# A change to a kernel

A Trainium2 kernel in raw Bass. Each change is traced through the code before it is run; then its result is given, and at the end why.

## The inputs

From the reference program:

~~~python
D_MODEL = 1024
BATCH = 1
SEQ = 512
DEPTH = 1
MEM_LEN = 256
CONV_WIDTH = D_MODEL // 2
CONV_K = 3
ATT_HEADS = 8
HEAD_DIM = 64
ATT_WIDTH = ATT_HEADS * HEAD_DIM
KV_GROUPS = 2
Q_PER_KV = ATT_HEADS // KV_GROUPS
KV_WIDTH = KV_GROUPS * HEAD_DIM
MIX_WIDTH = CONV_WIDTH + ATT_WIDTH
CMP_BLOCK = 32
CMP_STRIDE = 16
CMP_HIDDEN = 256
SLC_BLOCK = 64
N_SELECT = 16
WINDOW = 512
Q_BLOCK = 128
ROPE_THETA = 10000.0
X_HEADS = 4
X_HEAD_DIM = D_MODEL // X_HEADS
D_FF = -(-8 * D_MODEL // (3 * 256)) * 256
EPS = 1e-6
FORCE = 1e4
W_IN_COLS = 3 * CONV_WIDTH + ATT_WIDTH + 6 * KV_WIDTH + 3 * ATT_HEADS
GRID_W = 64
MEM_TOKENS = 256
MLSTM_HEADS = 4
MLSTM_QK_DIM = 64
MLSTM_V_DIM = 128
MLSTM_CHUNK = 64
MLSTM_CONV = 5
NA_HEADS = 8
NA_HEAD_DIM = 32
NA_WIN_ROWS = 8
NA_WIN_COLS = 16
MEM_HEADS = 4
MEM_HEAD_DIM = 64
N_BRANCH = 3
D_FF_2 = 4 * D_MODEL
MLSTM_QK_W = MLSTM_HEADS * MLSTM_QK_DIM
MLSTM_V_W = MLSTM_HEADS * MLSTM_V_DIM
NA_W = NA_HEADS * NA_HEAD_DIM
def setup_inputs(seed=0):
    out = dict(first_inputs(seed))
    for name, value in second_inputs(seed + 1).items():
        if name != "x":
            out[name + "_2"] = value
    return out
def setup_inputs(seed=0):
    import zlib
    import numpy as np
    out = dict(_drawn_inputs(seed))
    spreads = {}
    factors = {'pe_kc': 4.69,
     'conv_b_2': 8.0,
     'b_igate_2': 40.398,
     'g_mlstm_2': 3.849,
     'g_na_q_2': 8.0,
     'g_na_k_2': 8.0,
     'rpb_2': 48.682,
     'g_mem_2': 8.0,
     'g_mem_q_2': 8.0,
     'g_mem_k_2': 8.0}
    for name, (base, spread) in spreads.items():
        noise = np.random.default_rng([zlib.crc32(name.encode()), seed]).standard_normal(out[name].shape)
        drawn = base * np.exp(spread * noise) if base else spread * noise
        out[name] = __import__('jax').numpy.asarray(drawn.astype(out[name].dtype))
    for name, factor in factors.items():
        out[name] = (out[name] * factor).astype(out[name].dtype)
    return out
~~~

## The kernel

This version passes the check below. Parts that the changes do not touch are left out, as marked.

~~~python
from contextlib import ExitStack
import numpy as np
import concourse.bass as bass
from concourse import mybir
F32 = mybir.dt.float32
F32R = mybir.dt.float32r
I32 = mybir.dt.int32
ALU = mybir.AluOpType
ACT = mybir.ActivationFunctionType
X = mybir.AxisListType.X
P = 128
D, S, MEM = 1024, 512, 256
KT, ST, MT = D // P, S // P, MEM // P
EPS = 1e-6
HD = 64
# ... lines 16 to 27 left out
LOW = 512
# ... lines 29 to 33 left out
LH, LQ, LV = 4, 64, 128
MH, MD = 4, 64
HALVES = (slice(0, 64), slice(64, P))
QUARTERS = tuple(slice(32 * i, 32 * i + 32) for i in range(4))
ATT_ORDER = (0, 3, 1, 2)
# ... lines 39 to 54 left out
class Chunk:
    def __init__(self, group, srcs, kts, cols, split=True):
        self.group, self.srcs, self.kts, self.cols, self.split = group, srcs, kts, cols, split
# ... lines 58 to 62 left out
class Plan:
# ... lines 64 to 72 left out
        bank = self.banks[self.turn % len(self.banks)]
        self.turn += 1
        before = self.bank_owner.get(bank)
# ... lines 76 to 87 left out
    def group(self, name, mode, readers):
        g = self.groups[name] = Group(name, mode, readers)
        return g
    def columns(self, name, w, cols, readers="A", banks=None):
        g = self.group(name, "T", readers)
# ... lines 93 to 99 left out
    def rows(self, name, w, c0, halves, ntok, readers="A", k0=0, kts=8):
        g = self.group(name, "N", readers)
        for half in range(halves):
# ... lines 103 to 105 left out
            for i, part in enumerate(parts):
                r0 = (k0 + part[0]) * P
                src = w[r0:r0 + len(part) * P, c0 + 512 * half:c0 + 512 * half + 512]
# ... lines 109 to 112 left out
def make_plan(a):
# ... lines 114 to 118 left out
    g = p.group("gates", "G", "A")
# ... lines 120 to 122 left out
    for name in ("kc", "vc"):
        g = p.group("cmp_" + name, "C", "A")
# ... lines 125 to 142 left out
    for s, (k0, n) in enumerate(FF_PARTS):
        g = p.group(f"gu{s}", "T", "A")
# ... lines 145 to 157 left out
    g = p.group("if", "I", "A")
# ... lines 159 to 167 left out
    p.columns("gate2", w2, [2576 + b * D + cp * 256 for cp in range(4) for b in range(3)],
              banks={8: (3,), 9: (2,), 10: (0, 1)})
    p.use(0, 1, 2, 3)
    for cp in range(4):
        g = p.group(f"proj2_{cp}", "T", "V")
        cs = slice(cp * 256, cp * 256 + 256)
        c = Chunk(g, [(0, 4, 0, 256, a["w_proj_mlstm_2"][:, cs]), (4, 6, 0, 256, a["w_proj_na_2"][:, cs]),
                      (6, 8, 0, 256, a["w_proj_mem_2"][:, cs])], list(range(8)), 256)
# ... lines 176 to 184 left out
    for c in p.chunks:
        c.home = HOMES.get(c.group.name) if c is c.group.chunks[0] else None
        c.before = None
# ... lines 188 to 199 left out
    def tell(self, ins, sem, n=1):
        self.mark(ins, sem, n)
        self.eng.wait_ge(sem, self.count[sem.name])
# ... lines 203 to 205 left out
    def link(self, ins):
        self.tell(ins, self.chain)
def low_pieces(c):
    return 1 if c.group.mode == "I" else -(-len(c.kts) * c.cols // LOW)
# ... lines 210 to 223 left out
def program(nc, a, out):
# ... lines 225 to 234 left out
    with ExitStack() as ctx:
# ... lines 236 to 239 left out
        h = sb("h", [P, ST, D])
# ... lines 241 to 243 left out
        stage = sb("stage", [P, 2, D])
        qbuf = sb("qbuf", [P, 2, S])
        junk_at = nc.sbuf_base
        junk = sb("junk", [P, D], mybir.dt.bfloat16)
# ... lines 248 to 252 left out
        rms = sb("rms", [P, 64])
# ... lines 254 to 256 left out
        shared = sb("share", [P, 512 + D])
        share, share2 = shared[:, 0:512], shared[:, 512:512 + D]
# ... lines 259 to 278 left out
        kxT, vx = at("kxT", 69696, [P, KT, MEM]), at("vx", 61504, [P, MT, D])
# ... lines 280 to 282 left out
        ynat = at("ynat", 32832, [P, ST, D])
# ... lines 284 to 289 left out
        mem_nat = at("mem_nat", 61504, [P, MT, D])
# ... lines 291 to 313 left out
        gnat = [at("gain_natural", 49216, [P, D]), shared[:, 0:D]]
# ... lines 315 to 327 left out
        mem_nat2 = at("mem_nat2", 61504, [P, MT, D])
# ... lines 329 to 351 left out
        gpost = share2
# ... lines 353 to 355 left out
        bank = [ctx.enter_context(nc.psum_tensor(f"bank{i}", [P, S], F32)) for i in range(8)]
# ... lines 357 to 368 left out
        dense_done, dense_a, dense_v = sem("dense_done"), sem("dense_evac_act"), sem("dense_evac_dve")
        act_chain, dve_chain, pool_chain = sem("act_chain"), sem("dve_chain"), sem("pool_chain")
# ... lines 371 to 378 left out
        rms_done, xn_ready, tr_done = sem("rms_done"), sem("xn_ready"), sem("tr_done")
        q_ready, hi_done, lo_done, h_ready = sem("q_ready"), sem("hi_done"), sem("lo_done"), sem("h_ready")
# ... lines 381 to 418 left out
        gnat_in, y_sq = sem("gain_natural_in"), sem("y_squared")
        y_q, y_hi, y_lo, out_done = sem("y_q"), sem("y_hi"), sem("y_lo"), sem("out_done")
        block = ctx.enter_context(nc.Block())
        def evacuated(eng, n):
            for r, rank in plan.tiles[n][2].items():
                eng.wait_ge({"A": dense_a, "V": dense_v, "H": hid_q, "X": vx_taken, "N": n_in}[r], rank)
# ... lines 425 to 469 left out
        def mem_item(a):
            hd, qt = a // ST, a % ST
            return slice(MD * (hd % 2), MD * (hd % 2) + MD), hd, qt * P
# ... lines 473 to 486 left out
        def _(sp):
# ... lines 488 to 512 left out
            before = {
# ... lines 514 to 516 left out
                "ox": lambda: (post_gain("norm_x_post", h_ready, 4),
                               natural_gain(0, "norm_ffn_pre", xn_ready, ntile["hx", 3] + 1)),
                "down0": lambda: second_memory(),
                "gu2": lambda: (post_gain("norm_ffn_post", h_ready, 8),
# ... lines 521 to 535 left out
            def natural_gain(i, name, dead, count):
                sp.wait_ge(dead, count)
                sp.dma_start(gnat[i][:, :], a[name].rearrange("(o d) -> o d", o=1).broadcast_to([P, D]))\
# ... lines 539 to 542 left out
            def post_gain(name, dead, count):
                sp.wait_ge(dead, count)
                sp.dma_start(gpost[:, :], a[name].rearrange("(o d) -> o d", o=1).broadcast_to([P, D]))\
# ... lines 546 to 577 left out
            for c in plan.chunks:
# ... lines 579 to 581 left out
                if c is c.group.chunks[0] and c.group.name in before:
                    before[c.group.name]()
# ... lines 584 to 586 left out
                if c.group.name == "gate2":
                    i = c.group.chunks.index(c)
# ... lines 589 to 600 left out
                for k0, k1, c0, c1, src in c.srcs:
                    width = c.cols if c.group.mode != "I" else 16
# ... lines 603 to 606 left out
            for half in range(2):
                for j in range(ST):
                    evacuated(sp, G["dn3"].tiles[4 * half + j])
                    cs = slice(512 * half, 512 * half + 512)
                    sp.dma_start(ov[:, j, cs], h[:, j, cs]).then_inc(out_done, 16)
# ... lines 612 to 617 left out
        def split_slot(c, t):
            if t is raw:
                slot = raw[:, c.n % RAW, :]
                if c.group.mode == "I":
                    return slot[:, 0:P].rearrange("p (k q e) -> p k q e", q=4, e=4)
            else:
                slot = t[:, c.turn, :] if c.home is None else homes[c.home][t is wl][:, :]
                if c.group.mode == "I":
# ... lines 626 to 628 left out
        def _(pool):
# ... lines 630 to 648 left out
            def low_parts(upto):
                while done[0] < len(splits) and splits[done[0]].n <= upto:
                    c = splits[done[0]]
                    done[0] += 1
                    if c.group.mode == "I":
# ... lines 654 to 659 left out
                    if c.group.mode == "I":
# ... lines 661 to 663 left out
                    for o in range(0, width, LOW):
                        cs = slice(o, min(o + LOW, width))
                        ins = pool.tensor_tensor(low[:, cs], full[:, cs], high[:, cs], ALU.subtract)
# ... lines 667 to 679 left out
            for s in range(STEPS):
# ... lines 681 to 689 left out
                if ph is not None:
                    qt = ATT_ORDER[ph // 2]
                    pool.wait_ge(o_taken, ph + 1)
                    own.tell(pool.tensor_tensor(yatt[:, qt, :], yatt[:, qt, :], branch(ph), ALU.add), y_added)
            low_parts(G["qk2"].chunks[0].n)
            used(pool, G["if"].chunks[0])
            pool.wait_ge(h_ready, 12)
# ... lines 697 to 745 left out
        STATS = [("x", j) for j in range(4)] + [("mem", j) for j in range(2)] + [("att", j) for j in ATT_ORDER]
        for ph, nx in (("yo", "hx"), ("yx", "hf"), ("yf", "h2")):
            if ph == "yf":
                STATS += [("mem2", j) for j in range(2)]
            STATS += [k for j in range(ST) for k in ((ph, j), (nx, j))]
        STATS += [("h4", j) for j in range(4)]
# ... lines 752 to 767 left out
        def _(act):
            own = Own(act, act_chain)
            done = [0]
            def high(upto):
                while done[0] < len(splits) and splits[done[0]].n <= upto:
# ... lines 773 to 778 left out
                    if c.group.name == "vx" and c.home is not None:
                        act.wait_ge(pv_done, 2 * ST * PER_GROUP)
                    if c.group.name == "gu0" and c.home is not None:
                        act.wait_ge(x_out, 2 * XH)
                    if c.group.name == "up0" and c.home is not None:
                        group_used(act, "proj2_3")
                    if c.group.mode == "I":
                        act.wait_ge(spread_zero, 1)
                    own.tell(act.copy(split_slot(c, wh), split_slot(c, raw)), wh_done)
            def stat(key, src, width):
                i = STATS.index(key)
                if key[0] == "x":
                    act.wait_ge(x_in[key[1]], 16)
                r = rms[:, i:i + 1]
                own.link(act.activation(junk[:, 0:width], src, ACT.Square, accum_out=r))
                own.tell(act.activation(r, r, ACT.Sqrt, bias=eps_col[:, 0:1], scale=1.0 / width), rms_done)
# ... lines 795 to 820 left out
            def evac(group, write, between=None):
                g = G[group]
                for c in g.chunks:
                    high(c.n + 1)
                    for n, first, last, m, ks in c.tiles:
                        if last and "A" in plan.tiles[n][2]:
                            act.wait_ge(dense_done, n + 1)
                            write(g.tiles.index(n), tile_bank(n))
# ... lines 829 to 835 left out
            own.link(act.activation(rms[:, 63:64], eps_col[:, 0:1], ACT.Sqrt))
            stat(("x", 0), h[:, 0, :], D)
            high(0)
            stat(("x", 1), h[:, 1, :], D)
            hi(ntile["x", 0])
            stat(("x", 2), h[:, 2, :], D)
            high(1)
            hi(ntile["x", 1])
            stat(("x", 3), h[:, 3, :], D)
# ... lines 845 to 848 left out
            own.tell(act.activation(angk[:, :, :], ang[:, :, :], ACT.Sin, scale=0.5), rope_sin)
# ... lines 850 to 866 left out
            def pieces_out(ps):
                for c, k, q in ps:
                    if k == q == 0:
                        high(c.n + 1)
                    if q == 7 and c.group.name in copy_out:
                        n = c.tiles[k][0]
                        act.wait_ge(dense_done, n + 1)
                        own.tell(copy_out[c.group.name](c.group.tiles.index(n), tile_bank(n)), dense_a)
# ... lines 875 to 878 left out
            def conv_root():
                own.link(act.activation(rms[:, 63:64], eps_col[:, 0:1], ACT.Sqrt))
                act.wait_ge(conv_ss, 1)
                own.tell(act.activation(small[:, 40:44], bank[3][:, 0:ST], ACT.Sqrt, bias=eps_col[:, 0:1],
                                        scale=1.0 / 512), conv_rms)
                own.link(act.activation(rms[:, 63:64], eps_col[:, 0:1], ACT.Exp))
# ... lines 885 to 889 left out
            for c in range(ST):
# ... lines 891 to 893 left out
                own.tell(act.activation(pc[:, c % 2, :, 0:NCMP], scb[:, :, :], ACT.Exp, scale=HD ** -0.5), c_exp)
                pieces_out(cmp_pieces(c))
            def att_square(i):
                act.wait_ge(y_added, 2 * i + 2)
                k = STATS.index(("att", ATT_ORDER[i]))
                own.link(act.activation(junk[:, 0:S], yatt[:, ATT_ORDER[i], :], ACT.Square, accum_out=rms[:, k:k + 1]))
            for s in range(STEPS):
                if s < len(ITEMS):
# ... lines 902 to 904 left out
                    for g in range(GROUPS):
                        act.wait_ge(s_taken, 2 * s + g + 1)
                        own.tell(act.activation(prob[:, s % 2, g, 0:n], prob[:, s % 2, g, 0:n], ACT.Exp,
                                                bias=small[:, 4 * (s % 2) + g:4 * (s % 2) + g + 1],
                                                scale=-1.0,
# ... lines 910 to 921 left out
                if s == STAT_STEP:
                    act.wait_ge(mem_in, 16)
                    stat(("mem", 0), mem_nat[:, 0, :], D)
                    stat(("mem", 1), mem_nat[:, 1, :], D)
# ... lines 926 to 931 left out
                if s in (20, 21, 29):
                    att_square((20, 21, 29).index(s))
                if s == len(ITEMS):
                    k = STATS.index(("att", ATT_ORDER[0]))
                    own.tell(act.activation(rms[:, k:k + 3], rms[:, k:k + 3], ACT.Sqrt, bias=eps_col[:, 0:1],
                                            scale=1.0 / 512), rms_done, 3)
# ... lines 938 to 942 left out
            def post_halves(group, yname, hname, src_ready, following, later=None):
                g = G[group]
                summed = yname == "yf"
                def square(t, acc):
                    half, j = t // 4, t % 4
                    cs = slice(512 * half, 512 * half + 512)
                    n = g.tiles[t]
                    if summed and half == 0:
                        evacuated(act, n)
                        src = ynat[:, j, cs]
# ... lines 953 to 955 left out
                    own.tell(act.activation(junk[:, 0:512], src, ACT.Square, accum_out=acc), y_sq)
                for c in g.chunks[:2]:
                    high(c.n + 1)
                for j in range(ST):
                    square(j, rms[:, 56 + j:57 + j])
                    own.link(act.activation(rms[:, 56 + j:57 + j], rms[:, 56 + j:57 + j], ACT.Identity,
                                            bias=eps_col[:, 0:1], scale=1.0 / D))
                for c in g.chunks[2:]:
                    high(c.n + 1)
                for j in range(ST):
                    i = STATS.index((yname, j))
                    if j == ST - 1:
                        high(following.n + 1)
                    square(4 + j, rms[:, i:i + 1])
                    own.tell(act.activation(rms[:, i:i + 1], rms[:, i:i + 1], ACT.Sqrt, bias=rms[:, 56 + j:57 + j],
                                            scale=1.0 / D), rms_done)
                    if j:
                        hi(ntile[hname, j - 1])
                    residual_stat(hname, j, src_ready)
                if later:
                    high(later.n)
                hi(ntile[hname, 3])
            def residual_stat(hname, j, src_ready):
                act.wait_ge(h_ready, src_ready + j + 1)
                stat((hname, j), h[:, j, :], D)
# ... lines 981 to 1018 left out
            for s in range(3):
# ... lines 1020 to 1031 left out
                if s == 0:
                    act.wait_ge(mem2_in, 16)
                    stat(("mem2", 0), mem_nat2[:, 0, :], D)
                    stat(("mem2", 1), mem_nat2[:, 1, :], D)
                    evac("down0", lambda t, src: own.tell(
                        act.copy(ynat[:, t % 4, 512 * (t // 4):512 * (t // 4) + 512], src[:, :]), dense_a))
# ... lines 1038 to 1053 left out
            own.link(act.activation(gate_rows[:, 2, :], gate_rows[:, 2, :], ACT.Exp, scale=-1.0))
# ... lines 1055 to 1059 left out
            own.tell(act.activation(gate_rows[:, 5, :], gate_rows[:, 5, :], ACT.Exp, scale=-1.0), gr_em)
# ... lines 1061 to 1074 left out
            def n_root(i):
# ... lines 1076 to 1078 left out
                own.tell(act.activation(r, r, ACT.Sqrt, bias=eps_col[:, 0:1], scale=1.0 / (ND if i < 4 else MD)),
# ... lines 1080 to 1145 left out
            for g in range(NH * ST // 2 + 1):
# ... lines 1147 to 1150 left out
                if g < NH * ST // 2:
                    for s in (2 * g, 2 * g + 1):
                        n, o = item_keys(s), item_keys(s) * (s % 2)
                        act.wait_ge(a_taken, s + 1)
                        own.tell(act.activation(nprob[:, g % 2, o:o + n], nprob[:, g % 2, o:o + n], ACT.Exp,
                                                bias=small[:, s % 4:s % 4 + 1], scale=-1.0,
# ... lines 1157 to 1172 left out
            own.tell(act.activation(small[:, 16:32], small[:, 16:32], ACT.Sqrt, bias=eps_col[:, 0:1],
                                    scale=1.0 / LV), n_norm)
# ... lines 1175 to 1212 left out
            for j in range(ST):
                evacuated(act, G["out2"].tiles[j])
                own.link(act.activation(junk[:, 0:512], h[:, j, 0:512], ACT.Square,
                                        accum_out=rms[:, 56 + j:57 + j]))
                own.link(act.activation(rms[:, 56 + j:57 + j], rms[:, 56 + j:57 + j], ACT.Identity,
                                        bias=eps_col[:, 0:1], scale=1.0 / D))
            for j in range(ST):
                r = rms[:, STATS.index(("h4", j)):STATS.index(("h4", j)) + 1]
# ... lines 1221 to 1224 left out
                own.tell(act.activation(r, r, ACT.Sqrt, bias=rms[:, 56 + j:57 + j], scale=1.0 / D), rms_done)
# ... lines 1226 to 1244 left out
        def _(dve):
            own = Own(dve, dve_chain)
            def xn(phase, j, width):
                i = ntile[phase, j]
                k = STATS.index((phase, j))
                dve.wait_ge(rms_done, k + 1)
                own.link(dve.reciprocal(rms[:, k:k + 1], rms[:, k:k + 1]))
                if i >= 2:
                    dve.wait_ge(tr_done, NT[i - 2][3] + NT[i - 2][2])
                if phase in NATURAL:
                    dve.wait_ge(gnat_in, 16 * (NATURAL.index(phase) + 1))
                    own.tell(dve.scalar_tensor_tensor(out=stage[:, i % 2, :], in0=h[:, j, :], scalar=rms[:, k:k + 1],
                                                      in1=gnat[phase == "h4"][:, :], op0=ALU.mult, op1=ALU.mult),
                             xn_ready)
                    return
                dst = mem_nat[:, j, :] if phase == "mem" else stage[:, i % 2, 0:width]
                own.tell(dve.tensor_scalar(dst, SOURCES[phase][:, j, :], rms[:, k:k + 1], None, ALU.mult), xn_ready)
            def lows(phase, j):
                i = ntile[phase, j]
                for b in range(NT[i][2]):
                    r = NT[i][3] + b
                    dst, n = turned(i, b, 1)
                    top, _ = turned(i, b, 0)
                    dve.wait_ge(hi_done, r + 1)
                    own.tell(dve.tensor_tensor(dst, TB[r % 2][:, 0:n * P].rearrange("p (k t) -> p k t", k=n),
                                               top.bitcast(F32), ALU.subtract), lo_done)
# ... lines 1271 to 1291 left out
            def norm(phase, ntok, width):
                for j in range(ntok):
                    xn(phase, j, width)
# ... lines 1295 to 1297 left out
            def tile_in(name, t):
                n = G[name].tiles[t]
                dve.wait_ge(dense_done, n + 1)
                return tile_bank(n)
            dve.wait_ge(vec_tr, 1)
            own.link(dve.tensor_copy(gcol[:, 0:8], SB[1][:, 0:8]))
            norm("x", ST, D)
# ... lines 1305 to 1312 left out
            own.link(dve.tensor_scalar(angk[:, :, :], ang[:, :, :], float(1 / (2 * np.pi)), MAGIC, ALU.mult, ALU.add))
            own.link(dve.tensor_scalar(angk[:, :, :], angk[:, :, :], -MAGIC, None, ALU.add))
            for part in TWO_PI:
                own.link(dve.scalar_tensor_tensor(out=ang[:, :, :], in0=angk[:, :, :], scalar=-part, in1=ang[:, :, :],
                                                  op0=ALU.mult, op1=ALU.add))
# ... lines 1318 to 1321 left out
            for o in (0, 32):
                own.link(dve.tensor_scalar(cosT[:, :, o:o + 32], angk[:, :, :], -2.0, 1.0, ALU.mult, ALU.add))
# ... lines 1324 to 1332 left out
            def rope_q(j):
# ... lines 1334 to 1339 left out
                def add(tt, x, y):
                    s4 = lambda z: z.rearrange("p (g t) d -> p g t d", g=GROUPS)
                    own.tell(tt(out_v, s4(x), s4(y), ALU.add), rot_ready)
                rotate(add, src, 8, j)
            def rope_k(j):
                evacuated(dve, G["kv"].tiles[j])
                dve.wait_ge(rot_tr, 4 + j - 1)
                for br in range(2):
                    src = kvn[:, j, 256 * br:256 * br + P].rearrange("p (g d) -> p g d", g=GROUPS)
                    dst = qrot[:, j % 2, br * P:br * P + P].rearrange("p (g d) -> p g d", g=GROUPS)
                    def add(tt, x, y, dst=dst, br=br):
                        ins = tt(dst, x, y, ALU.add)
                        own.tell(ins, rot_ready) if br else own.link(ins)
                    rotate(add, src, GROUPS, j)
# ... lines 1354 to 1361 left out
            for i, f in enumerate((fk, fv)):
                src = tile_in("kcvc", i)
                for g in range(GROUPS):
                    ps = slice(HD * g, HD * g + HD)
                    for odd in range(2):
                        s = src[ps, odd:odd + 1]
                        tokens = bass.AP(s.tensor, s.offset, [[s.ap[0][0], HD], [2, CMP // 2], [CSTRIDE, NCMP]])
                        ins = dve.tensor_tensor(f[HD * odd:HD * odd + HD, :, g * NCMP:(g + 1) * NCMP], tokens,
                                                bc(peT[ps, i, odd::2, None], [HD, CMP // 2, NCMP]), ALU.add)
                        own.tell(ins, dense_v) if g == odd == 1 else own.link(ins)
# ... lines 1372 to 1386 left out
            for hh in range(4):
                ps = slice(32 * hh, 32 * hh + 32)
                own.tell(dve.tensor_copy(vbd[ps, :, hh, :], TB[1][ps, 0:P].rearrange("p (g d) -> p g d", g=GROUPS)),
                         cmp_kv_in)
            def kc_add(tt, x, y):
                own.tell(tt(kcr[0:NCMP, :].rearrange("p (g d) -> p g d", g=GROUPS), x, y, ALU.add), kc_rot)
# ... lines 1393 to 1403 left out
            def conv(ct):
                src = tile_in("xin", ct)
                evacuated(dve, G["cg"].tiles[ct])
                own.tell(dve.tensor_tensor(zT[:, ct, 2:S + 2], zT[:, ct, 2:S + 2], src[:, :], ALU.mult), dense_v)
                w = lambda k: gcol[:, COL["conv_w"] + 4 * k + ct:COL["conv_w"] + 4 * k + ct + 1]
                own.link(dve.tensor_scalar(qbuf[:, 0, :], zT[:, ct, 0:S], w(0), None, ALU.mult))
                for k in (1, 2):
                    own.link(dve.scalar_tensor_tensor(out=qbuf[:, 0, :], in0=zT[:, ct, k:S + k], scalar=w(k),
                                                      in1=qbuf[:, 0, :], op0=ALU.mult, op1=ALU.add))
                evacuated(dve, G["bg"].tiles[ct])
                own.tell(dve.tensor_tensor(yconv[:, ct, :], qbuf[:, 0, :], bgT[:, ct, :], ALU.mult), conv_y)
            def conv_inverse():
                dve.wait_ge(conv_rms, 1)
                own.link(dve.reciprocal(small[:, 40:44], small[:, 40:44]))
# ... lines 1418 to 1427 left out
            for c in range(ST):
# ... lines 1429 to 1431 left out
                for g in range(GROUPS):
                    own.link(dve.tensor_tensor(scb[:, 4 * g:4 * g + 4, :],
                                               SB[g][:, 0:4 * NCMP].rearrange("p (h j) -> p h j", h=4),
                                               bc(cmask[:, c, None, :], [P, 4, NCMP]), ALU.add))
                own.link(dve.tensor_reduce(small[:, 16:24], scb[:, :, :], X, ALU.max))
                own.tell(dve.tensor_tensor(scb[:, :, :], scb[:, :, :], bc(small[:, 16:24, None], [P, 8, NCMP]),
                                           ALU.subtract), c_shift)
                dve.wait_ge(c_exp, c + 1)
                own.link(dve.tensor_reduce(small[:, 24:32], pc[:, c % 2, :, 0:NCMP], X, ALU.add))
                own.link(dve.reciprocal(small[:, 24:32], small[:, 24:32]))
                own.link(dve.tensor_tensor(small[:, 32:40], small[:, 24:32], gates[:, c, 0:24:3], ALU.mult))
                if c == 0:
                    own.link(dve.tensor_scalar(small[:, 32:40], small[:, 32:40], small[:, 95:96], None, ALU.mult))
                dve.wait_ge(c_tr, c + 1)
                if c:
                    dve.wait_ge(c_out, c)
                own.tell(dve.tensor_copy(pcT[:, :, :], TB[0][:, 0:2 * P].rearrange("p (g q) -> p g q", g=2)), c_trin)
                dve.wait_ge(c_out, c + 1)
                own.tell(dve.tensor_tensor(yatt[:, c, :].rearrange("p (h d) -> p h d", h=8),
                                           bank[3][:, :].rearrange("p (h d) -> p h d", h=8),
                                           bc(small[:, 32:40, None], [P, 8, HD]), ALU.mult), c_used)
            def branch_out(ph):
                qt, br = ATT_ORDER[ph // 2], ph % 2
                dve.wait_ge(s_exp, 8 * ph + 8)
                den, scale = small[:, 16 + 8 * (ph % 2):24 + 8 * (ph % 2)], small[:, 32:40]
                own.link(dve.reciprocal(scale, den))
                own.link(dve.tensor_tensor(scale, scale, gates[:, qt, 1 + br:24:3], ALU.mult))
                dve.wait_ge(pv_done, 4 * ph + 4)
                if ph >= 2:
                    dve.wait_ge(y_added, ph - 1)
                v = lambda z: z.rearrange("p (h d) -> p h d", h=8)
                return dve.tensor_tensor(v(branch(ph)), v(bank[2 + br][:, :]), bc(scale[:, :, None], [P, 8, HD]), ALU.mult)
            for s in range(STEPS):
                if s < len(ITEMS):
                    qt = ITEMS[s][0]
                    n = (qt + 1) * P
                    if s >= 2:
                        dve.wait_ge(pt_done, 2 * s - 2)
                    dve.wait_ge(s_done, 2 * s + 2)
                    for g in range(GROUPS):
                        o = 4 * (s % 2) + g
                        own.tell(dve.tensor_tensor_reduce(
                            out=prob[:, s % 2, g, 0:n], in0=SB[g][:, 0:n], in1=causal[:, 512 - n:512],
                            scale=-HD ** -0.5, scalar=3e38, op0=ALU.add, op1=ALU.min, accum_out=small[:, o:o + 1]),
                            s_taken)
                if CONV_STEP <= s < CONV_STEP + 4:
                    conv(s - CONV_STEP)
                if SUM_STEP + 2 <= s < SUM_STEP + 4:
                    conv_scaled(2 * (s - SUM_STEP - 2))
                if 1 <= s <= len(ITEMS):
                    i = s - 1
                    k = ITEMS[i][0] + 1
                    dve.wait_ge(pt_done, 2 * i + 2)
                    if i >= 2:
                        dve.wait_ge(pv_done, i - 1)
                    own.tell(dve.tensor_copy(probT[:, i % 2, 1, 0:k, :],
                                             TB[1][:, 0:k * P].rearrange("p (k q) -> p k q", k=k)), pt_v)
                if branch_step(s) is not None:
                    own.tell(branch_out(branch_step(s)), o_taken)
                if s == STAT_STEP + 1:
                    xn("mem", 0, D)
                    xn("mem", 1, D)
                if s == SUM_STEP + 1:
                    conv_inverse()
                if MEM_STEP + 1 <= s < MEM_STEP + 3:
                    ql("mem", s - MEM_STEP - 1)
            first, second, third, last = ATT_ORDER
            xn("att", first, 512)
            own.link(branch_out(2 * ST - 1))
            dve.wait_ge(y_added, 2 * ST - 1)
            own.tell(dve.tensor_tensor(yatt[:, last, :], yatt[:, last, :], branch(2 * ST - 1), ALU.add), o_taken)
            xn("att", second, 512)
            ql("att", first)
            xn("att", third, 512)
            ql("att", second)
            xn("att", last, 512)
            ql("att", third)
            ql("att", last)
            def post_halves(group, yname, hname, gains, squared):
                g = G[group]
# ... lines 1512 to 1545 stand in the diff
            def attention(scores, mx, exp_, normed, tr, pts, outs, prob_, probT_, items, final):
                for it in range(items):
                    c = it % 2
                    dve.wait_ge(scores, it + 1)
                    if it >= 2:
                        dve.wait_ge(exp_, it - 1)
                    own.tell(dve.tensor_reduce(small[:, c:c + 1], SB[c][:, 0:MEM], X, ALU.max, negate=True), mx)
                    dve.wait_ge(exp_, it + 1)
                    own.link(dve.reciprocal(small[:, 4 + c:5 + c], small[:, 2 + c:3 + c]))
                    own.tell(dve.tensor_scalar(prob_[:, c, :], prob_[:, c, :], small[:, 4 + c:5 + c], None, ALU.mult),
                             normed)
                    if it % 4 == 0 and it:
                        copy_t(it // 4 - 1, tr, pts, outs, probT_)
                    if it % 4 == 2 and it > 4:
                        final(it // 4 - 1)
                copy_t(items // 4 - 1, tr, pts, outs, probT_)
                final(items // 4 - 1)
            def copy_t(hd, tr, pts, outs, probT_):
                sem_out, per_head = outs
                dve.wait_ge(tr, ST * (hd + 1))
                if hd:
                    dve.wait_ge(sem_out, per_head * hd)
                own.tell(dve.tensor_copy(probT_[:, 1, :], TB[1][:, :]), pts)
            def x_low(hd):
                for dt in range(2):
                    dve.wait_ge(x_hi, 2 * hd + dt + 1)
                    own.tell(dve.tensor_tensor(oxTl[:, 2 * hd + dt, :], bank[2 + dt][:, :],
                                               oxTh[:, 2 * hd + dt, :].bitcast(F32), ALU.subtract), x_lo)
            attention(x_scores, x_max, x_exp, x_norm, x_tr, x_ptv, (x_out, 2), xprob, xprobT, XH * ST,
                      x_low)
            post_halves("ox", "yx", "hf", 2, 8)
            ht = 0
            def hid_low():
                dve.wait_ge(hid_hi, ht + 1)
                k = HID_SLOT[ht] if ht < 22 else (ht - 22) % 8
                own.tell(dve.tensor_tensor(hidl[:, k, :], qbuf[:, ht % 2, :], hidh[:, k, :].bitcast(F32),
                                           ALU.subtract), hid_lo)
            for s in range(3):
                for c in G[f"gu{s}"].chunks:
                    evacuated(dve, c.tiles[0][0])
                    n = c.tiles[1][0]
                    dve.wait_ge(dense_done, n + 1)
                    own.tell(dve.tensor_tensor(qbuf[:, ht % 2, :], silu[:, ht % 2, :], tile_bank(n)[:, :], ALU.mult),
                             hid_q)
                    hid_low()
                    ht += 1
                if s == 0:
                    xn("mem2", 0, D)
                    xn("mem2", 1, D)
                    ql("mem2", 0)
                    ql("mem2", 1)
                    continue
                for t in range(8 if s == 1 else 0):
                    if t == 0:
                        evacuated(dve, G["down0"].tiles[7])
                    half, j = t // 4, t % 4
                    src = tile_in(f"down{s}", t)
                    y = ynat[:, j, 512 * half:512 * half + 512]
                    own.tell(dve.tensor_tensor(y, y, src[:, :], ALU.add), dense_v)
            post_halves("down2", "yf", "h2", 3, 16)
            R = gate_rows
            evacuated(dve, G["if"].tiles[0])
            dve.wait_ge(ifb_in, 64)
            own.link(dve.tensor_scalar(R[:, 0, :], R[:, 0, :], small[0:36, 88:89], None, ALU.add))
            own.link(dve.tensor_scalar(R[:, 1, :], R[:, 1, :], small[0:36, 89:90], None, ALU.add))
            own.tell(dve.scalar_tensor_tensor(out=R[:, 2, :], in0=R[:, 1, :], scalar=-1.0, in1=R[:, 1, :],
                                              op0=ALU.mult, op1=ALU.max), gr_lin)
            own.link(dve.memset(R[:, 3:5, :], 0.0))
            for ct in range(4):
                w = lambda k: gcol[:, COL["conv_w_2"] + 4 * k + ct:COL["conv_w_2"] + 4 * k + ct + 1]
                cb = gcol[:, COL["conv_b_2"] + ct:COL["conv_b_2"] + ct + 1]
                evacuated(dve, G["qk2"].tiles[ct])
                own.link(dve.tensor_scalar(qkT[:, ct, :], qkc[:, ct, 0:S], w(0), cb, ALU.mult, ALU.add))
                for k in range(1, 5):
                    ins = dve.scalar_tensor_tensor(out=qkT[:, ct, :], in0=qkc[:, ct, k:S + k], scalar=w(k),
                                                   in1=qkT[:, ct, :], op0=ALU.mult, op1=ALU.add)
                    own.tell(ins, qk_conv) if k == 4 else own.link(ins)
            dve.wait_ge(gr_ln, 1)
            own.link(dve.scalar_tensor_tensor(out=R[:, 1, :], in0=R[:, 1, :], scalar=0.0, in1=R[:, 2, :],
                                              op0=ALU.min, op1=ALU.subtract))
            fw, bw = slice(0, 4), slice(32, 36)
            for ps, step in ((fw, 1), (bw, -1)):
                own.link(dve.tensor_tensor_scan(R[ps, 3, ::step], bc(ones[ps, 0:1], [4, S]), R[ps, 1, ::step], 0.0,
                                                ALU.mult, ALU.add))
# ... lines 1630 to 1634 left out
            own.tell(dve.tensor_tensor(R[:, 5, :], R[:, 3, :], R[:, 4, :], ALU.add), gr_max)
# ... lines 1636 to 1650 left out
            def head_sum(i):
# ... lines 1652 to 1662 left out
                own.tell(dve.tensor_reduce(head_roots(i)[:, 0:heads], sq.rearrange("p (h d) -> p h d", h=heads), X,
                                           ALU.add), n_raw)
            def head_norm(i):
# ... lines 1666 to 1670 left out
                own.link(dve.reciprocal(r, r))
# ... lines 1672 to 1712 left out
            def l_result(it):
# ... lines 1714 to 1722 left out
                own.link(dve.reciprocal(den, den))
                for tt in range(ST):
# ... lines 1725 to 1729 left out
                    else:
                        ins = dve.scalar_tensor_tensor(out=y, in0=o, scalar=r, in1=y, op0=ALU.mult, op1=ALU.add)
# ... lines 1732 to 1737 left out
            def m_scaled(a):
                c = a % 2
                dve.wait_ge(m_exp, a + 1)
                own.link(dve.reciprocal(small[:, 4 + c:5 + c], small[:, 2 + c:3 + c]))
# ... lines 1742 to 1747 left out
            for it in range(2 * LH + 1):
                if it < 2 * LH:
# ... lines 1750 to 1753 left out
                    for si in range(ST):
                        off, n, t0 = span(d, si)
                        a_s = acol[:, 0, si, 32 * d + hd:32 * d + hd + 1]
                        own.tell(dve.tensor_scalar(decay[:, it % 2, off:off + n], maxb[:, it % 2, t0:t0 + n], a_s, 0.0,
                                                   ALU.add, ALU.min), l_shift)
# ... lines 1759 to 1778 left out
            for g in range(NH * ST // 2 + 1):
                if g < NH * ST // 2:
                    for s in (2 * g, 2 * g + 1):
# ... lines 1782 to 1787 left out
                        own.tell(dve.tensor_tensor_reduce(
                            out=nprob[:, g % 2, o:o + n], in0=QB[s % 4][:, 0:n],
                            in1=(edge_bias if qt == EDGE else inner_bias)[hd], scale=-1.0,
                            scalar=3e38, op0=ALU.add, op1=ALU.min, accum_out=small[:, s % 4:s % 4 + 1]), a_taken)
# ... lines 1792 to 1801 left out
                if 11 <= g < 11 + ST:
# ... lines 1803 to 1805 left out
                    own.tell(dve.tensor_reduce(small[:, 16 + LH * j:16 + LH * j + LH],
                                               square.rearrange("p (h d) -> p h d", h=LH), X, ALU.add), n_raw)
            dve.wait_ge(n_norm, 11)
            own.link(dve.reciprocal(small[:, 16:32], small[:, 16:32]))
# ... lines 1810 to 1816 left out
            own.link(dve.reciprocal(small[:, 32:64], small[:, 32:64]))
            for half, o in enumerate((hraw, bank[3][:, :])):
                r = small[:, 32 + 16 * half:48 + 16 * half]
                ins = dve.tensor_tensor(
                    hna[:, :, 4 * ND * half:4 * ND * half + 4 * ND].rearrange("p q (h d) -> p q h d", h=4),
                    o.rearrange("p (q h d) -> p q h d", q=ST, h=4),
                    bc(r.rearrange("p (q h) -> p q h", q=ST)[:, :, :, None], [P, ST, 4, ND]), ALU.mult)
                own.tell(ins, xn_ready, ST) if half else own.link(ins)
# ... lines 1825 to 1828 left out
            for j in range(ST):
                lows("hm", j)
# ... lines 1831 to 1843 left out
            for cp in range(4):
                for m in range(2):
                    dve.wait_ge(gate_ready, 2 * cp + m + 1)
                    gate = [g[:, k, :] for g, b0, b1 in sg(2 * cp + m) for k in range(b1 - b0)]
                    for b in range(3):
                        src = tile_in(f"proj2_{cp}", 3 * m + b)
                        dst = qbuf[:, m, :] if b == 0 else stage[:, 0, (b - 1) * S:b * S]
                        own.tell(dve.tensor_tensor(dst, gate[b], src[:, :], ALU.mult), dense_v)
                    own.link(dve.tensor_tensor(qbuf[:, m, :], qbuf[:, m, :], stage[:, 0, 0:S], ALU.add))
                    own.tell(dve.tensor_tensor(qbuf[:, m, :], qbuf[:, m, :], stage[:, 0, S:2 * S], ALU.add), y_q)
# ... lines 1854 to 1856 left out
            def onto_h(name, t):
                half, j = t // 4, t % 4
                src = tile_in(name, t)
                y = h[:, j, 512 * half:512 * half + 512]
                own.tell(dve.tensor_tensor(y, y, src[:, :], ALU.add), dense_v)
            for t in range(4):
                onto_h("out2", t)
            for j in range(ST):
                onto_h("out2", 4 + j)
                if j:
                    lows("h4", j - 1)
                xn("h4", j, D)
            lows("h4", 3)
# ... lines 1870 to 1879 left out
        def _(pe):
# ... lines 1881 to 1913 left out
            def last_half(c, xh, xl, phase, onto=None):
                def add_row(j):
                    t = G[onto].tiles[ST + j]
                    evacuated(pe, t)
                    pe.matmul(tile_bank(c[3].tiles[j][0])[:, :], ident[:, :], ynat[:, j, S:D], start=False, stop=False)
# ... lines 1919 to 1944 left out
            def low_ready(c, k):
                need = low_before[c.n] + (1 if c.group.mode == "I" else -(-(k + 1) * c.cols // LOW))
# ... lines 1947 to 1949 left out
            def product(c, k_tile, xh, xl, ntok=S, piece=None, part=None, between=None):
                if True:
                    g = c.group
# ... lines 1953 to 1963 left out
                    for n, first, last, m, ks in c.tiles[k_tile:k_tile + 1]:
# ... lines 1965 to 1978 left out
                        elif g.mode == "N":
                            js = slice(m * P, (m + 1) * P)
# ... lines 1981 to 1989 left out
                        elif piece is None:
                            cs = slice(m * P, (m + 1) * P)
                            for q, k in enumerate(ks):
                                pe.matmul(ps[:, t0:t1], ch[:, k, cs], xh[:, k, t0:t1], start=q == 0, stop=False)
                                pe.matmul(ps[:, t0:t1], ch[:, k, cs], xl[:, k, t0:t1], start=False, stop=False)
                            for q, k in enumerate(ks):
                                low_ready(c, k)
                                mm = pe.matmul(ps[:, t0:t1], cl[:, k, cs], xh[:, k, t0:t1], start=False,
                                               stop=q == len(ks) - 1)
                        else:
                            for q, k in enumerate(ks):
                                if piece != q:
                                    continue
                                cs = slice(m * P, (m + 1) * P)
                                low_ready(c, k)
                                mm = three(ps[:, t0:t1], ch[:, k, cs], cl[:, k, cs], xh[:, k, t0:t1],
# ... lines 2006 to 2012 left out
            def x_pieces(ps):
                for c, k, q in ps:
                    if c.group.name == "kx":
# ... lines 2016 to 2096 left out
            for c in range(ST):
                if c:
                    pe.wait_ge(c_shift, c)
                for t in range(PER_GROUP):
                    for g in range(GROUPS):
                        ps = slice(HD * g, HD * g + HD)
# ... lines 2103 to 2123 left out
            for s in range(STEPS):
                if s < len(ITEMS):
# ... lines 2126 to 2129 left out
                    for g in range(GROUPS):
                        ps = slice(HD * g, HD * g + HD)
# ... lines 2132 to 2309 left out
            for it in range(2 * LH + 1):
# ... lines 2311 to 2315 left out
                if it < 2 * LH:
# ... lines 2317 to 2322 left out
                    ps = slice(LQ * (hd % 2), LQ * (hd % 2) + LQ)
# ... lines 2324 to 2356 left out
            def window_scores(g):
# ... lines 2358 to 2365 left out
                for s in (2 * g, 2 * g + 1):
                    hd, qt = window(s)
                    q = s % 4
                    ps = slice(ND * q, ND * q + ND)
# ... lines 2370 to 2380 left out
            def window_values(s, weights):
                hd, qt = window(s)
                vs = slice(hd * ND, (hd + 1) * ND)
# ... lines 2384 to 2449 left out
def kernel(**inputs):
# ... lines 2451 to 2460 left out
    out = nc.dram_tensor("out_0", (1, S, D), F32, kind="ExternalOutput").ap()
# ... lines 2462 to 2464 left out
~~~

## The check

Each version is built for the chip and then run in the instruction-level simulator with its race detector on. The run must end, and the outputs must be finite and agree with the reference within bounds. A version can fail by a data race, a semaphore race, a deadlock, NaN or inf, wrong values, a read of memory that it has not written, or a refusal by the build. The simulator fills memory that was never written with NaN and refuses most reads of bytes that still belong to an earlier tile. The race detector takes semaphore waits and drains, with what follows from them, as order. Queue order serves between TensorE's matmuls and transposes, except in the row-tile case below; on another engine it does not order a compute instruction's write after an earlier compute instruction's read, whatever the distance. It also counts as data races, when nothing orders them, two engines on one PSUM bank and 32-partition quadrant, reads included; two matmuls from different row tiles of one tiling mode into one bank and quadrant; and two Pool instructions in which different Q7 cores both read or both write the same 16 partitions, the cores being counted from each operand's start partition. A wait on an engine's compute instruction covers its earlier compute instructions. Most reads of SBUF or PSUM bytes last written under another tensor's name are refused, padding included.

## Change 1, to the kernel above

~~~diff
--- before.py
+++ after.py
@@ -1512,34 +1512,39 @@
                 summed = yname == "yf"
                 dve.wait_ge(gpost_in, 16 * gains)
                 def take(t):
-                    half, j = t // 4, t % 4
-                    cs = slice(512 * half, 512 * half + 512)
-                    y = ynat[:, j, cs]
-                    if summed and half == 0:
+                    y = ynat[:, t, 0:S]
+                    if summed:
                         own.tell(dve.tensor_tensor(y, y, tile_in(group, t)[:, :], ALU.add), dense_v)
                 def scale(t):
-                    half, j = t // 4, t % 4
-                    cs = slice(512 * half, 512 * half + 512)
-                    y = ynat[:, j, cs]
+                    y = ynat[:, t, 0:S]
                     dve.wait_ge(y_sq, squared + t + 1)
-                    if summed and half == 0:
-                        own.link(dve.tensor_tensor(y, y, gpost[:, cs], ALU.mult))
+                    if summed:
+                        own.link(dve.tensor_tensor(y, y, gpost[:, 0:S], ALU.mult))
                     else:
-                        own.tell(dve.tensor_tensor(y, tile_in(group, t)[:, :], gpost[:, cs], ALU.mult), dense_v)
+                        own.tell(dve.tensor_tensor(y, tile_in(group, t)[:, :], gpost[:, 0:S], ALU.mult), dense_v)
+                def scale_last(j):
+                    dve.wait_ge(y_sq, squared + ST + j + 1)
+                    own.tell(dve.tensor_tensor(ynat[:, j, S:D], tile_in(group, ST + j)[:, :], gpost[:, S:D], ALU.mult),
+                             dense_v)
+                def residual(j):
+                    k = STATS.index((yname, j))
+                    dve.wait_ge(rms_done, k + 1)
+                    own.link(dve.reciprocal(rms[:, k:k + 1], rms[:, k:k + 1]))
+                    own.tell(dve.scalar_tensor_tensor(out=h[:, j, :], in0=ynat[:, j, :], scalar=rms[:, k:k + 1],
+                                                      in1=h[:, j, :], op0=ALU.mult, op1=ALU.add), h_ready)
                 for t in range(ST):
                     take(t)
                 for t in range(ST):
                     scale(t)
-                for j in range(ST):
-                    k = STATS.index((yname, j))
-                    take(4 + j)
-                    scale(4 + j)
-                    dve.wait_ge(rms_done, k + 1)
-                    own.link(dve.reciprocal(rms[:, k:k + 1], rms[:, k:k + 1]))
-                    own.tell(dve.scalar_tensor_tensor(out=h[:, j, :], in0=ynat[:, j, :], scalar=rms[:, k:k + 1],
-                                                      in1=h[:, j, :], op0=ALU.mult, op1=ALU.add), h_ready)
-                    if j:
-                        lows(hname, j - 1)
+                scale_last(0)
+                residual(0)
+                scale_last(1)
+                xn(hname, 0, D)
+                for j in range(1, ST):
+                    if j > 1:
+                        scale_last(j)
+                    residual(j)
+                    lows(hname, j - 1)
                     xn(hname, j, D)
                 lows(hname, 3)
             post_halves("out", "yo", "hx", 1, 0)
~~~

### Trace

1. The diff is one hunk, inside the DVE `post_halves`.
- `take(t)` and `scale(t)`: reduced to half 0 (`ynat[:, t, 0:S]`, `gpost[:, 0:S]`); they are called only for t = 0..3. They touch `y_sq`, `dense_v`, `dense_done` and the tile banks.
- New `scale_last(j)`: the old `scale(4 + j)`. It waits on `y_sq`, reads the bank of tile `ST + j`, writes `ynat[:, j, S:D]` and increments `dense_v`.
- New `residual(j)`: the old `rms_done` wait, reciprocal and update of `h[:, j, :]`, with an increment of `h_ready`.
- Loop order: `scale_last(1)` now comes before `xn(hname, 0, D)`; trips j = 1..3 follow.

2. Are the rewritten helpers the same instructions? With S = 512 and D = 1024, the old `cs` for half 0 is 0:512, which is `0:S`. For half 1 it is 512:1024, which is `S:D`. The old `take(4 + j)` had half = 1 and emitted nothing, and so carried no wait. The old `scale(4 + j)` always took the `else` branch, with the wait `squared + (4 + j) + 1`. This equals `squared + ST + j + 1`. Operands, shapes and waits are identical, with one PSUM input and one SBUF input, which VectorE accepts.

3. DVE order, unrolled, with L = `scale_last`, R = `residual`, X = `xn`, W = `lows`.
- Old: L0 R0 X0 | L1 R1 W0 X1 | L2 R2 W1 X2 | L3 R3 W2 X3 | W3.
- New: L0 R0 L1 X0 | R1 W0 X1 | L2 R2 W1 X2 | L3 R3 W2 X3 | W3.

On trip j = 1, `j > 1` is false, so L1 is not repeated. On trips j = 2 and 3 the sequence is unchanged. The only difference is the swap of X0 and L1. Per call, `dense_v` still gets 8 increments, `h_ready` 4 and `xn_ready` 4, each semaphore in its old order. Ranks keep their meaning for the waiters.

4. ACT order in its `post_halves`, second loop, quoted: `square(4 + j, rms[:, i:i + 1])`, the Sqrt on `rms_done`, `if j: hi(ntile[hname, j - 1])`, `residual_stat(hname, j, src_ready)`. Unrolled:
- j = 0: sq4, root y0, `act.wait_ge(h_ready, src_ready + 1)`, stat h0.
- j = 1: sq5, root y1, hi(h0), wait `h_ready` +2, stat h1.
- j = 3: `high(following.n + 1)`, sq7, root y3, hi(h2), stat h3.

5. Can L1 ahead of X0 close a cycle through ACT? For the first call (`squared` = 0), L1 waits `y_sq >= 0 + 4 + 1 + 1 = 6`, the sixth square, sq5. ACT reaches sq5 after `wait_ge(h_ready, src_ready + 1)` and stat h0. That increment comes from R0, which still stands before L1 on DVE. Stat h0 holds no DVE wait. The first ACT wait that depends on X0 is hi(h0), which stands after sq5 and root y1. The body of `hi` is left out, but its position is printed. For the other calls the values are 8 + 6 = 14 and 16 + 6 = 22, with the same chain. The ACT side leaves no cycle.

6. Can it close a cycle through PE? L1 also waits `dense_done >= n + 1` for tile 5 of the group, through `tile_in`, and sq5 needs the same tile. A deadlock follows if PE waits on `xn_ready` for tile (hname, 0) before it issues tile 5. Most PE lines are left out: of `last_half(c, xh, xl, phase, onto=None)` only the head and `add_row` are printed. It takes a `phase`, which is consistent with transposes of the next phase being interleaved with tiles 4..7.

What the printed lines constrain: in the passing order, X0 needs R0, which needs tile 4, and W0 comes after R1, which needs tile 5. So the transposes of h0 come after tile 4, and may stand before tile 5 or after it. ACT consumes them, in hi(h0), only after sq5. That lag of one tile fits a PE order of tile 4, tile 5, transposes of h0. The printed lines show no PE wait that puts X0 ahead of tile 5, and they do not exclude one.

7. The bank for tile 5. `plan.tiles[n][2]` lists readers, and `bank_owner` gives an earlier owner, so PE waits for an earlier tile's evacuation. With four banks in turn, tile 5 reuses the bank of tile 1, freed by `scale(1)` or `take(1)`. Both stand before L0 in either order. With fewer banks the earlier owner is still a tile up to 4, freed by L0 at the latest. The bank list for these groups is left out; X0 increments only `xn_ready` and frees no dense bank.

8. Does X0, now later, or L1, now earlier, lose an order on data?
- L1 writes `ynat[:, 1, S:D]`. In the summed call PE reads these bytes in `add_row`: `pe.matmul(tile_bank(c[3].tiles[j][0])[:, :], ident[:, :], ynat[:, j, S:D], start=False, stop=False)`. That matmul goes into the same tile's bank with `stop=False`, so a later matmul finishes the tile. `dve.wait_ge(dense_done, n + 1)` in `tile_in` covers the read.
- L1 reads the bank that ACT's sq5 reads. The Trainium skill, page "PSUM — Partial Sum Buffer", states that two engines on one bank and quadrant collide even when both only read. `dve.wait_ge(y_sq, squared + ST + j + 1)` is met by the increment attached to sq5 itself, so the two reads are apart.
- L1 reads `gpost[:, S:D]` after `dve.wait_ge(gpost_in, 16 * gains)`. The next `post_gain` waits for `h_ready` at 4 or 8, which is R3, after L3.
- `ynat` starts at byte 32832 and spans 4 × 1024 × 4 = 16384 bytes, ending at 49216, where `gnat[0]` starts. There is no overlap with what X0 reads.
- Does X0 hold a wait that L1 relied on? X0 waits on `rms_done`, `tr_done` and `gnat_in`. Earlier users of the `ynat` region were already ordered before L0 and `scale(0..3)`, which write the same tensor ahead of X0 in the old order. For ("h", 0), `tr_done` concerns `stage[:, i % 2, :]`, which L1 does not touch.

9. Same-engine neighbours. The Trainium skill, page "VectorE: DVE Perf Modes", warns that a read after a write on the same engine needs a semaphore. Every instruction here goes through `own.tell` or `own.link`, and `tell` ends with `self.eng.wait_ge(sem, self.count[sem.name])`. R0 is complete before L1 issues, L1 before X0, and X0 before R1. R1 reads `ynat[:, 1, :]` after L1 has completed.

10. The `rms_done` values. STATS runs y0, h0, y1, h1 per phase, with indices 10, 11, 12, 13 for "yo" and "hx". R0 waits for 11, X0 for 12 and R1 for 13. L1 follows sq5, which follows stat h0, so 12 is already reached when X0 waits. ACT is the only engine that increments `rms_done` and `y_sq` in the printed lines, each through `tell`, so each value has one source. The `xn_ready` waiter in `natural_gain` counts up to tile ("hx", 3), whose place is unchanged.

11. Weighing. The arithmetic, the operands and the semaphore counts are unchanged, and no allocation is added. The riskiest moved access is L1's bank read and its write to `ynat[:, 1, S:D]`, closed by `dve.wait_ge(y_sq, squared + ST + j + 1)` and the `dense_done` wait in `tile_in`. The one open risk is a deadlock if PE transposes h0 before it issues tile 5, which would be certain on every schedule but rests on lines left out. The printed ACT order points to the other arrangement. The forecast is a pass, with deadlock as the next most likely result.

Verdict before the run: it passes the check (chance of passing: 77 in 100).

### Result

The version passed the check. It also gave the right result on a Trainium2 chip.

## Why change 1 passed

A near version failed with a data race:

~~~text
PsumBankConflict: PSUM bank conflict (core 0): Activation READ(bank0) and the earlier DVE READ(bank0) both use PSUM bank 0, partitions 0-31, and nothing orders them: the earlier instruction is DVE instruction #385 and engine Activation is only synchronized with DVE instructions through #382.
Prior Instruction I-5427 : DVE TensorTensor wait:S[dense_done]>=38 out=[dt.float32@ynat_64_set+512:[[4096, 128], [1, 512]]] in=[dt.float32@bank0_set:[[512, 128], [1, 512]], dt.float32@share_set+1024:[[1536, 128], [1, 512]]] op=AluOpType.mult  update:S[dve_chain]++1
[cut]
~~~

From that version to this one:

~~~diff
--- before.py
+++ after.py
@@ -1524,9 +1524,11 @@
                         own.tell(dve.tensor_tensor(y, tile_in(group, t)[:, :], gpost[:, 0:S], ALU.mult), dense_v)
                 def scale_last(j):
-                    own.link(dve.tensor_tensor(ynat[:, j, S:D], tile_in(group, ST + j)[:, :], gpost[:, S:D], ALU.mult))
+                    dve.wait_ge(y_sq, squared + ST + j + 1)
+                    own.tell(dve.tensor_tensor(ynat[:, j, S:D], tile_in(group, ST + j)[:, :], gpost[:, S:D], ALU.mult),
+                             dense_v)
                 def residual(j):
                     k = STATS.index((yname, j))
                     dve.wait_ge(rms_done, k + 1)
-                    own.tell(dve.reciprocal(rms[:, k:k + 1], rms[:, k:k + 1]), dense_v)
+                    own.link(dve.reciprocal(rms[:, k:k + 1], rms[:, k:k + 1]))
                     own.tell(dve.scalar_tensor_tensor(out=h[:, j, :], in0=ynat[:, j, :], scalar=rms[:, k:k + 1],
                                                       in1=h[:, j, :], op0=ALU.mult, op1=ALU.add), h_ready)
~~~

The change only swaps `scale_last(1)` ahead of `xn(hname, 0, D)`. The weak place is the bank read in `scale_last`: VectorE reads `tile_in(group, ST + j)`, and ScalarE squares the same tile in `square(4 + j, ...)`. The `dense_done` wait orders each reader after TensorE, not after the other reader.

The deciding rule comes from the check and from the Trainium skill, page "PSUM — Partial Sum Buffer": two engines on one bank and quadrant collide, reads included. The message agrees.

The line that keeps it right is `dve.wait_ge(y_sq, squared + ST + j + 1)`, carried over from the old `scale(4 + j)`. The square itself increments `y_sq`, so VectorE reads after ScalarE has finished.

The near version lacks that wait. Its I-5427 writes `ynat_64_set+512` from `bank0_set` and `share_set+1024` and updates `dve_chain`: this is `scale_last(0)` under `own.link`, with `gpost[:, S:D]` at 512 + 512. The Activation instruction is cut; it is likely `square(4, ...)`. Moving `dense_v` onto the reciprocal, behind `rms_done`, delays the bank's release but does not order the two reads. The near version on a chip: not run.

The earlier wait closes no printed cycle through ScalarE: between `square(4, ...)` and `square(5, ...)` the only printed wait on VectorE is the one for `residual(0)`, which still precedes `scale_last(1)`.

The trace in hindsight. Step 8 decided it by naming the `y_sq` wait for the shared bank read; steps 3 and 5 reduced the change to one swap and cleared the ScalarE cycle. The counts hold: 6, 14, 22 for `y_sq`; 11, 12, 13 for `rms_done`; 49216 for the end of `ynat`.

Step 7 is false in "X0 increments only `xn_ready`": its reciprocal goes through `own.link` and increments `dve_chain` too. This was harmless.

Steps 5 (body of `hi`), 6 (TensorE order), 7 (four banks in turn) and 8 (the square's bank source) rested on left-out lines. The completed run settles step 6: the passing version has no deadlock through TensorE. The near message shows that ScalarE does read such a bank.

To carry over. When a VectorE read of a PSUM tile is split into a new helper or moved earlier, check that it keeps its wait on the other engine that reads the same bank, since a wait on the matmul orders neither reader against the other. Then check that this wait can be met without the instruction that was overtaken.
